# A change to a kernel

A Trainium2 kernel in Tile for eight cores. Each change is traced through the code before it is run; then its result is given, and at the end why.

## The inputs

From the reference program:

~~~python
D_MODEL = 2048
BATCH = 1
SEQ = 256
DEPTH = 1
CHUNK = 64
N_HEADS_M = 4
HEAD_DIM_M = 256
D_M = N_HEADS_M * HEAD_DIM_M
N_HEADS_SB = 8
HEAD_DIM_SB = 128
D_SB = N_HEADS_SB * HEAD_DIM_SB
CONV_W = 4
D_FF = 5632
D_PLE = 256
Q_BLOCK = 128
ALPHA = (2.0 * DEPTH) ** 0.25
BETA = (8.0 * DEPTH) ** -0.25
LN_EPS = 1e-5
NEG_BIG = -1e30
F_BIAS_LO = 3.0
F_BIAS_HI = 6.0
IN_COLS = 4 * D_M + 2 * N_HEADS_M + 3 * D_SB + 2 * D_MODEL
kernel_name = "hybrid_mlstm_stickbreaking_macaron_deepnorm"
_drawn_inputs = setup_float32
def setup_float32(seed: int = 0) -> dict:
    key = jax.random.key(0)
    ks = jax.random.split(key, 24)
    f32 = jnp.float32
    def nrm(k, shape, scale):
        return jax.random.normal(k, shape, f32) * scale
    col_scale = jnp.concatenate([
        jnp.ones((2 * D_M,), f32), jnp.full((D_M,), BETA, f32),
        jnp.ones((D_M + 2 * N_HEADS_M + 2 * D_SB,), f32), jnp.full((D_SB,), BETA, f32),
        jnp.ones((2 * D_MODEL,), f32)])
    f_bias = jnp.linspace(F_BIAS_LO, F_BIAS_HI, N_HEADS_M, dtype=f32)
    b_gates_m = jnp.concatenate([nrm(ks[5], (DEPTH, N_HEADS_M), 0.1),
                                 f_bias[None, :] + nrm(ks[6], (DEPTH, N_HEADS_M), 0.1)], axis=-1)
    return {
        "x": nrm(ks[0], (BATCH, SEQ, D_MODEL), 1.0),
        "p": nrm(ks[1], (DEPTH, BATCH, SEQ, D_PLE), 1.0),
        "ffn1_w1": nrm(ks[2], (DEPTH, D_MODEL, D_FF), D_MODEL ** -0.5),
        "ffn1_w3": nrm(ks[3], (DEPTH, D_MODEL, D_FF), D_MODEL ** -0.5),
        "ffn1_w2": nrm(ks[4], (DEPTH, D_FF, D_MODEL), BETA * D_FF ** -0.5),
        "ln1_g": 1.0 + nrm(ks[7], (DEPTH, D_MODEL), 0.02),
        "ln1_b": nrm(ks[8], (DEPTH, D_MODEL), 0.02),
        "w_in": nrm(ks[9], (DEPTH, D_MODEL, IN_COLS), D_MODEL ** -0.5) * col_scale,
        "b_gates_m": b_gates_m,
        "conv_m": nrm(ks[10], (DEPTH, CONV_W, 2 * D_M), CONV_W ** -0.5),
        "norm_m": 1.0 + nrm(ks[11], (DEPTH, D_M), 0.02),
        "w_up_m": nrm(ks[12], (DEPTH, D_M, D_MODEL), BETA * D_M ** -0.5),
        "w_up_sb": nrm(ks[13], (DEPTH, D_SB, D_MODEL), BETA * D_SB ** -0.5),
        "w_out": nrm(ks[14], (DEPTH, D_MODEL, D_MODEL), BETA * D_MODEL ** -0.5),
        "ln2_g": 1.0 + nrm(ks[15], (DEPTH, D_MODEL), 0.02),
        "ln2_b": nrm(ks[16], (DEPTH, D_MODEL), 0.02),
        "ffn2_w1": nrm(ks[17], (DEPTH, D_MODEL, D_FF), D_MODEL ** -0.5),
        "ffn2_w3": nrm(ks[18], (DEPTH, D_MODEL, D_FF), D_MODEL ** -0.5),
        "ffn2_w2": nrm(ks[19], (DEPTH, D_FF, D_MODEL), BETA * D_FF ** -0.5),
        "ln3_g": 1.0 + nrm(ks[20], (DEPTH, D_MODEL), 0.02),
        "ln3_b": nrm(ks[21], (DEPTH, D_MODEL), 0.02),
        "w_ple_gate": nrm(ks[22], (DEPTH, D_MODEL, D_MODEL), D_MODEL ** -0.5),
        "w_ple_proj": nrm(ks[23], (DEPTH, D_PLE, D_MODEL), D_PLE ** -0.5),
    }
def setup_float32(seed=0):
    import zlib
    import numpy as np
    out = dict(_drawn_inputs(seed))
    spreads = {}
    factors = {'ln1_g': 3.088,
     'ln1_b': 2.885,
     'norm_m': 8.0,
     'ln2_g': 3.022,
     'ln2_b': 3.196,
     'ln3_g': 3.201,
     'ln3_b': 3.073}
    for name, (base, spread) in spreads.items():
        noise = np.random.default_rng([zlib.crc32(name.encode()), seed]).standard_normal(out[name].shape)
        drawn = base * np.exp(spread * noise) if base else spread * noise
        out[name] = jnp.asarray(drawn.astype(out[name].dtype))
    for name, factor in factors.items():
        out[name] = (out[name] * factor).astype(out[name].dtype)
    return out
def setup_inputs():
    return {k: jnp.asarray(v).astype(jnp.bfloat16) for k, v in setup_float32(0).items()}
~~~

## The kernel

This version passes the check below. Parts that the changes do not touch are left out, as marked.

~~~python
from concourse import mybir
import concourse.bass as bass
from concourse.masks import make_identity
from concourse.replica_groups import get_cc_xor_peer_info
BF = mybir.dt.bfloat16
F32 = mybir.dt.float32
ACT = mybir.ActivationFunctionType
ALU = mybir.AluOpType
AX = mybir.AxisListType
ALPHA = 2.0 ** 0.25
EPS = 1e-5
VSUM = ((1, 1), (2, 1), (3, 0))
MERGE = ((1, 1), (2, 1))
ALL = ("core_a", "core_b", "hbm")
GROUPS = [list(range(8))]
def input_shard_spec():
    col = (None, None, ALL)
    row = (None, ALL, None)
    quad = (None, ("core_a", "core_b"), None)
    return {
        "ffn1_w1": col, "ffn1_w3": col, "ffn1_w2": quad,
        "ffn2_w1": col, "ffn2_w3": col, "ffn2_w2": quad,
        "w_up_m": col, "w_up_sb": col, "w_out": row,
        "w_ple_gate": col, "w_ple_proj": col,
    }
def kernel(tc, ins, outs):
    from contextlib import ExitStack
    with ExitStack() as es:
        _body(tc, ins, outs, es)
class Task:
    def __init__(self, gen, prio, r):
        self.gen, self.prio, self.r, self.req = gen, prio, r, None
class Sched:
    GAP = 0.15
    def __init__(self):
        self.ev, self.free, self.pool = {}, {}, {}
        self.tasks, self.end, self.cur, self.gate = [], 0.0, None, {}
    def fire(self, name, dt=0.0):
        self.ev[name] = self.end + dt
    def add_pool(self, kind, items):
        self.pool[kind] = [(0.0, it) for it in items]
    def get(self, kind):
        self.pool[kind].sort(key=lambda x: x[0])
        return self.pool[kind].pop(0)[1]
    def rel(self, kind, it):
        self.pool[kind].append((self.end, it))
    def spawn(self, gen, dt=0.2, prio=None):
        t = Task(gen, self.cur.prio if prio is None else prio, self.end + dt)
        self.tasks.append(t)
        self.advance(t, init=True)
# ... lines 51 to 75 left out
        for kind, n in needs.items():
# ... lines 77 to 106 left out
def _st(eng, dur, r=None, **needs):
    return (eng, dur, needs, r)
def _ev(*names):
    return ("ev", names)
def _body(tc, ins, outs, es):
    nc = tc.nc
    pid = nc.partition_id()
    ds = bass.ds
    V, S, G, T = nc.vector, nc.scalar, nc.gpsimd, nc.tensor
    ET = mybir.EngineType
    sch = Sched()
# ... lines 118 to 123 left out
    big = [xp.tile([128, 2, 8, 128], BF, name=f"big{h}") for h in range(2)]
    qb = [xp.tile([128, 2, 4, 128], BF, name=f"qb{h}") for h in range(2)]
    ydb = [xp.tile([128, 8, 256], BF, name=f"ydb{h}") for h in range(2)]
    xgb = [xp.tile([128, 2, 8, 128], BF, name=f"xgb{h}") for h in range(2)]
    hj1 = xp.tile([128, 256], BF, name="hj1")
    hj2 = [xp.tile([128, 128], BF, name=f"hj2{h}") for h in range(2)]
# ... lines 130 to 133 left out
    WINDOW = [8.0]
# ... lines 135 to 148 left out
    def a2a(dst, src):
        return exchange(dst, src, 1.46, rearrange="R p S f -> S p R f")
    def ag(dst, src, us=1.46, more=False):
        return exchange(dst, src, us, more, repeat="R p f -> S p R f")
    PB = "PE"
    sch.add_pool("ps", list(range(8)))
    sch.add_pool("f", list(range(8)))
    sch.add_pool("b", list(range(6)))
    def swap(mine, theirs, buf):
        sem = cc.sems[semi[0]]
        semi[0] += 1
        for arm in tc.SwitchCoreId([ET.Pool], n=128):
            peer = get_cc_xor_peer_info(arm.logical, 1, node_id_4=arm.node_id_4)
            cc.remote_dma(theirs(arm.logical % 2), mine(arm.logical % 2), remote_sem=sem, pid=peer.peer_pid,
                          routing_id=peer.peer_routing_id, dma_engine_mask=peer.peer_dma_mask)
        cc.wait_inc(sem, 16, acquire=[buf])
        start = min(max(clk[0], sch.end + 0.8), sch.end + 0.8 + 0.5 * WINDOW[0])
        clk[0] = max(clk[0], start) + 0.4
        return start + 0.8
    def psum(dt=F32):
        i = sch.get("ps")
        t = pp.tile([128, 512] if dt == F32 else [128, 1024], dt, tag=f"ps{i}", name=f"ps{i}")
        return i, t
    def ft(shape=(128, 256)):
        i = sch.get("f")
        return i, tp.tile(list(shape), F32, tag=f"f{i}", name=f"ft{i}", bufs=1)
    def bt_(shape=(128, 256)):
        i = sch.get("b")
        return i, tp.tile(list(shape), BF, tag=f"b{i}", name=f"bt{i}", bufs=1)
    def cpy(eng, out, in_):
        if eng is S:
            return S.copy(out, in_)
        return eng.tensor_copy(out, in_)
    S.preload_act_table_set("natural_log_exp_and_others")
    inflight = []
    def ld(name):
        sch.ev[name] = clk[0] + 1.55
    pending_gate = [None]
    def sync_after(i, p):
        tc.add_manual_dep(i.ins, p.ins.name, mybir.DependencyInfo(
            mybir.DependencyClass.Sync, mybir.DependencyReason.DATA), reason="bounded queue")
    def dma(out, in_, us):
        i = nc.sync.dma_start(out=out, in_=in_)
        clk[0] = max(clk[0], sch.end + 1.25) + 0.985 * us
        if pending_gate[0] is not None:
            for g in pending_gate[0].split():
                sync_after(i, sch.gate[g])
            pending_gate[0] = None
        tot = us
        for j, (p, d) in enumerate(reversed(inflight)):
            tot += d
            if tot > WINDOW[0] and j >= 2:
                sync_after(i, p)
                break
        inflight.append((i, us))
        return i
    x = ins["x"][0]
    xr = x.rearrange("(h p) d -> p h d", p=128)
    xin = wp.tile([128, 2, 2048], BF, tag="wu", name="xin")
    class FFN:
        pass
    def alloc_ffn(n):
        f = FFN()
        ta, tc_ = ("wA", "wC") if n == 1 else ("wC", "wA")
        f.a = wp.tile([128, 16, 704], BF, tag=ta, name="w1t")
        f.b = wp.tile([128, 16, 704], BF, tag="wB", name="w3t")
        f.c = wp.tile([128, 6, 2048], BF, tag=tc_, name="w2t") if n == 1 else None
        f.tl = wp.tile([128, 16, 128], BF, tag="wtl", name="wtl")
        f.w1 = ins[f"ffn{n}_w1"][0].rearrange("(k p) f -> p k f", p=128)
        f.w3 = ins[f"ffn{n}_w3"][0].rearrange("(k p) f -> p k f", p=128)
        f.w2 = ins[f"ffn{n}_w2"][0]
        return f
    def send_hj(buf, name, needs):
        yield _ev(needs)
        yield _st("G", 0.1)
        sch.ev[name] = swap(lambda a: buf[0:64, :], lambda a: buf[64:128, :], buf[:])
        sch.fire("sent_" + name)
    def load_g1(f, k, n=2):
        for k0 in range(k, k + 2, n):
            dma(f.a[:, k0:k0 + n, 0:384], f.w1[:, k0:k0 + n, 0:384], 0.3 * n)
            dma(f.b[:, k0:k0 + n, 0:384], f.w3[:, k0:k0 + n, 0:384], 0.3 * n)
            if n == 1:
                ld(f"ldk{k0}")
    def load_g2(f, k):
        dma(f.a[:, k:k + 4, 384:704], f.w1[:, k:k + 4, 384:704], 1.0)
        dma(f.b[:, k:k + 4, 384:704], f.w3[:, k:k + 4, 384:704], 1.0)
    def load_w2(f, n):
        w2r = f.w2.rearrange("(a j) d -> a j d", a=2)
        mine = w2r[ds(par, 1), 0:640].rearrange("a (k p) d -> p (a k) d", p=128)
        own, other = 256 * par, 256 - 256 * par
        for i, a in enumerate((par, 1 - par)):
            tl = w2r[ds(a, 1), 640:704].rearrange("a p (q c) -> p (a q) c", q=4)
            dma(f.c[64 * i:64 * i + 64, 5, 0:1024].rearrange("p (q c) -> p q c", q=4), tl[:, :, ds(own, 256)], 0.4)
        for q in range(4):
            for i, off in enumerate((other, own)):
                o = 512 * q + 256 * (1 - i)
                dma(f.c[:, 0:5, o:o + 256], mine[:, :, ds(off + 512 * q, 256)], 1.0)
            ld(f"w2{n}{q}")
    par, hd = pid % 2, pid // 2
    f1 = alloc_ffn(1)
    for c in range(8):
        dma(xin[:, :, 256 * c:256 * c + 256], xr[:, :, 256 * c:256 * c + 256], 0.4)
        ld(f"ldx{c}")
        load_g1(f1, 2 * c, 2 if c else 1)
        ld(f"ldg{c}")
    for k in range(0, 16, 4):
        load_g2(f1, k)
        ld(f"ldh{k // 4}")
    ld("g21")
    load_w2(f1, 1)
    zw = cp.tile([128, 512], BF, name="zw")
    V.memset(zw[:], 0.0)
    zb = zw[:, 0:128]
    ident = cp.tile([128, 128], BF, name="ident")
    make_identity(nc, ident[:])
    identh = cp.tile([128, 128], BF, name="identh")
    V.tensor_scalar_mul(identh[:], ident[:], 0.5)
    def const(shape, val, name, dt=F32):
        t = cp.tile(shape, dt, name=name)
        V.memset(t[:], val)
        return t
    def tri(src, name, dt, fill, base, cf, cm):
        t = cp.tile([128, 128], dt, name=name)
        G.affine_select(out=t[:], in_=src[:], compare_op=ALU.is_ge, fill=fill, base=base,
                        pattern=[[cf, 128]], channel_multiplier=cm)
        return t
    ones_n = const([128, 128], 1.0 / 2048.0, "ones_n")
    epsc = const([128, 1], EPS, "epsc")
# ... lines 277 to 285 left out
    strict = tri(onef, "strict", F32, 0.0, -1, 1, -1)
    base = par * 1024 + hd * 256
    prow = cp.tile([128, 128], BF, name="prow")
    V.memset(prow[:], 0.0)
    pin = ap_.tile([128, 2, 256], BF, name="pin")
    bg = cp.tile([1, 8], BF, name="bg")
    def load_params():
        q = G
        for i, nm in enumerate(("ln1_g", "ln1_b", "ln2_g", "ln2_b", "ln3_g", "ln3_b")):
            q.dma_start(out=prow[16 * i:16 * i + 16, :], in_=ins[nm][0].rearrange("(m p) -> m p", p=128))
        q.dma_start(out=prow[96:97, :], in_=ins["norm_m"][0:1, ds(pid * 128, 128)])
        for c in range(2):
            q.dma_start(out=prow[97 + 4 * c:101 + 4 * c, :], in_=ins["conv_m"][0][:, ds(base + 128 * c, 128)])
        q.dma_start(out=bg[:], in_=ins["b_gates_m"][0:1, :])
    load_params()
    sch.ev["params"] = 16.0
    bgd = cp.tile([1, 2], F32, name="bgd")
    pcol = cp.tile([128, 128], F32, name="pcol")
# ... lines 304 to 306 left out
    diag = cp.tile([128, 8, 128], BF, name="diag")
    pT = ap_.tile([128, 2, 256], BF, name="pT")
    xT = wp.tile([128, 16, 256], BF, tag="wo", name="xT")
    hT = ap_.tile([128, 5, 256], BF, name="hT")
    res = [ap_.tile([128, 16, 16], F32, name=f"res{h}") for h in range(2)]
    def setup_params():
# ... lines 313 to 319 left out
        yield _st("V", 0.15)
        V.tensor_copy(bgd[:, 0:1], bg[:, ds(hd, 1)])
        V.tensor_copy(bgd[:, 1:2], bg[:, ds(hd + 4, 1)])
        sch.spawn(diags())
    def p_transpose():
        yield _ev("sent_a2A", "pin")
        yield _st("P", 0.3, ps=1)
        ip, pst = psum(BF)
        for h in range(2):
            for kk in range(2):
                T.transpose(pst[:, kk * 256 + h * 128:kk * 256 + h * 128 + 128],
                            pin[:, h, kk * 128:kk * 128 + 128], ident[:])
        yield _st("S", 0.5)
        S.copy(pT[:].rearrange("p k t -> p (k t)"), pst[:, 0:512])
        sch.rel("ps", ip)
        sch.fire("pT", 0.2)
    def diags():
        for i in range(8):
            yield _st("G", 0.58)
            G.tensor_scalar_mul(diag[:, i, :], ident[:], pcol[:, 97 + i:98 + i])
        sch.fire("diag")
    def first_res():
        yield _ev("xT7")
        for h in range(2):
            yield _st("V", 0.2)
            V.tensor_scalar_mul(res[h][:], xT[:, :, ds(pid * 16 + 128 * h, 16)], ALPHA)
        sch.fire("res0")
    srcs = [None, None]
    def evac(out, in_, name):
        e = "S" if sch.free.get("S", 0) <= sch.free.get("V", 0) else "V"
        yield _st(e, 0.33)
        sch.gate["a" + name[1:]] = cpy(S if e == "S" else V, out, in_)
        sch.fire(name)
    def y_partial(h, q, n, passes):
        if q == 0:
            srcs[h] = xp.tile([128, 2, 8, 128], BF, tag=f"src{h}", name=f"src{h}")
        sv = srcs[h][:, q // 2].rearrange("p s (m t) -> p m s t", t=16)
        for hf in range(2):
# ... lines 358 to 365 left out
            def ev_(hf=hf, ip=ip, ps=ps):
                yield from evac(sv[:, 4 * (q % 2) + 2 * hf:4 * (q % 2) + 2 * hf + 2],
                                ps[:, 0:256].rearrange("p (m s t) -> p m s t", m=2, s=8),
                                f"y{n}{'AB'[h]}{2 * q + hf}")
                sch.rel("ps", ip)
            sch.spawn(ev_())
    def chain(h, idn, n):
        li = n - 1
        c = "AB"[h]
        arr = []
        for z_ in range(2):
            yield _ev(*[f"y{n}{c}{4 * z_ + i}" for i in range(4)])
            yield _st("G", 0.1)
            arr.append(exchange(big[h][:, z_], srcs[h][:, z_], 0.73, rearrange="R p S f -> S p R f"))
            sch.fire(f"sent_a{n}{c}{z_}")
        sch.fire(f"sent_a{n}{c}")
# ... lines 382 to 385 left out
        st = tp.tile([128, 64], F32, tag="st", name="st")
# ... lines 387 to 442 left out
        var = tp.tile([128, 32], F32, tag="var", name="var")
# ... lines 444 to 475 left out
    def send_x(h, n, z_, src, ib):
        c = "AB"[h]
        if (n, h, z_) == (1, 1, 0):
            yield _ev("sent_qk0")
        yield _st("G", 0.1)
        one = (n, h) in MERGE
        t = ag(xgb[h][:, z_], src, 0.73, more=one and z_ == 0)
        if z_:
            sch.rel("b", ib)
            sch.ev[f"x{n}{c}"] = t - (0.0 if one else 0.4)
            sch.fire(f"sent_x{n}{c}")
    def next_res(h, li, z3, iz, lb):
        yield _st("V", 0.34)
        V.tensor_tensor(res[h][:], z3, lb(), ALU.add)
        sch.rel("f", iz)
        yield _st("V", 0.34)
        V.tensor_scalar_mul(res[h][:], res[h][:], ALPHA)
        sch.fire(f"res{li + 1}{'AB'[h]}")
    def xgv(h, k):
        return xgb[h][:, k // 8, :, 16 * (k % 8):16 * (k % 8) + 16]
    def sigmoid(e, in_, n):
        d = 0.07 + n * 0.00104
        yield _st("V", d)
        V.tensor_scalar(e, in_, -1.0, 80.0, ALU.mult, ALU.min)
        yield _st("S", d)
        S.activation(e, e, ACT.Exp)
        yield _st("S", d)
        S.activation(e, e, ACT.Ln, bias=1.0)
        yield _st("S", d)
        S.activation(e, e, ACT.Exp, scale=-1.0)
    def silu_mul(out, p1, p3, np_, n, banks, name):
        d = 0.07 + n * 0.00104
        yield _st("V", 0.0, f=1)
        ie, ef = ft()
        e = ef[0:np_, 0:n]
        yield from sigmoid(e, p1, n)
        yield _st("V", d)
        V.tensor_tensor(e, p1, e, ALU.mult)
        yield _st("V", d)
        V.tensor_tensor(out, e, p3, ALU.mult)
        sch.rel("f", ie)
        for b in banks:
            sch.rel("ps", b)
        sch.fire(name)
    def up_tile(f, n, h, rhs, j):
        t0 = 128 * h
        nm = f"h{n}{'AB'[h]}{j}"
        yield _st("P", 1.06 if n == 1 or j == 5 else 0.53, ps=1)
        ip, ps = psum()
        if j == 5:
            for k in range(16):
                T.matmul(ps[:, 0:128], lhsT=f.tl[:, k, :], rhs=rhs(k), start=(k == 0), stop=(k == 15))
            sch.spawn(silu_mul(hj2[h][0:64, :], ps[0:64, 0:128], ps[64:128, 0:128], 64, 128, [ip], nm))
            return
        for i, w in enumerate((f.a, f.b)):
            if i == 1:
                yield _st("P", 1.06 if n == 1 else 0.53, r=0.0)
            for k in range(16):
                if k == 8 and n == 2:
                    yield _st("P", 0.53, r=0.0)
                T.matmul(ps[:, 128 * i:128 * i + 128], lhsT=w[:, k, 128 * j:128 * j + 128], rhs=rhs(k),
                         start=(k == 0), stop=(k == 15))
        sch.spawn(silu_mul(hT[:, j, t0:t0 + 128], ps[:, 0:128], ps[:, 128:256], 128, 128, [ip], nm))
    def w2out(f, n, h):
        c = "AB"[h]
        t0 = 128 * h
        yield _ev(*[f"h{n}{c}{j}" for j in range(5)], *(["y1A7"] if n == 1 and h else []))
        w, ci = f().c, 1 if n == 1 else 3
        hj = hj1[:, t0:t0 + 128] if n == 1 else hj2[h][:]
        srcs[h] = xp.tile([128, 2, 8, 128], BF, tag=f"src{h}", name=f"src{h}")
        for z_ in range(2):
            sv = srcs[h][:, z_].rearrange("p s (m t) -> p m s t", t=16)
            yield _ev(f"w2{n}{2 * z_}", f"w2{n}{2 * z_ + 1}")
            for i in range(4):
                q, joint = 2 * z_ + i % 2, i // 2
                if joint:
                    yield _ev(f"hj1" if n == 1 else f"hj2{h}")
                yield _st("P", 2 * (5 + joint) * 0.067, ps=1)
                ip, ps = psum()
                for mm in range(2):
                    o = ps[:, mm * 128:mm * 128 + 128]
                    c0 = 512 * q + 256 * (1 - joint) + 128 * mm
                    for k in range(5):
                        T.matmul(o, lhsT=w[:, k, c0:c0 + 128], rhs=hT[:, k, t0:t0 + 128], start=(k == 0),
                                 stop=(k == 4 and not joint))
                    if joint:
                        c0 = 256 * q + 128 * mm
                        T.matmul(o, lhsT=w[:, 5, c0:c0 + 128], rhs=hj, start=False, stop=True)
                def ev_(i=i, ip=ip, ps=ps, sv=sv, z_=z_, joint=joint):
                    m0 = 4 * (i % 2) + (2 * par if joint else 2 - 2 * par)
                    yield from evac(sv[:, ds(m0, 2)], ps[:, 0:256].rearrange("p (m s t) -> p m s t", m=2, s=8),
                                    f"y{ci}{c}{4 * z_ + i}")
                    sch.rel("ps", ip)
                sch.spawn(ev_())
        if h == 1:
            sch.fire("ffn1_done" if n == 1 else "w2B")
    def tails(f, n):
        yield _ev(f"g2{n}")
        for i, w in enumerate((f().a, f().b)):
            yield _st("V", 0.6)
            V.tensor_copy(f().tl[:, :, 64 * i:64 * i + 64], w[:, :, 640:704])
        sch.fire(f"tl{n}")
    def ffn1_g1():
        a, b = f1.a, f1.b
        bk = []
        def xcp(e, c, pst, half, ip, last):
            o = xT[:, 2 * c:2 * c + 2, :].rearrange("p k t -> p (k t)")
            yield _st(e, 0.3)
            cpy(V if e == "V" else S, o[:, 256 * half:256 * half + 256], pst[:, 256 * half:256 * half + 256])
            sch.fire(f"xT{c}{half}")
            if half == 1:
                sch.fire(f"xT{c}")
            if last:
                sch.rel("ps", ip)
        def xpose(c):
            yield _ev(f"ldx{c}")
            for kk in range(2):
                if kk == 0 or c == 0:
                    yield _st("P", 0.22 if c < 3 else 0.26, ps=1)
                    ip, pst = psum(BF)
                for h in range(2):
                    T.transpose(pst[:, kk * 256 + h * 128:kk * 256 + h * 128 + 128],
                                xin[:, h, (2 * c + kk) * 128:(2 * c + kk) * 128 + 128], ident[:])
                if c == 0:
                    sch.spawn(xcp("VS"[kk], c, pst, kk, ip, True))
            if c:
                sch.spawn(xcp("V", c, pst, 0, ip, False))
                sch.spawn(xcp("S", c, pst, 1, ip, True))
        def acc(k, js=range(3)):
            for j in js:
                for i, w in enumerate((a, b)):
                    T.matmul(bk[j][1][:, 256 * i:256 * i + 256], lhsT=w[:, k, 128 * j:128 * j + 128], rhs=xT[:, k, :],
                             start=False, stop=(k == 15 and i == 1))
        for j in range(3):
            yield _st("P", 0.27, ps=1)
            bk.append(psum())
            T.matmul(bk[j][1][:, 0:512], lhsT=zb, rhs=zw[:], start=True, stop=False)
        yield from xpose(0)
        for c in range(8):
            if c == 0:
                yield _ev("ldk0", "xT00")
                yield _st("P", 0.7)
                acc(0)
                yield from xpose(1)
                yield _ev("ldk1", "xT0")
                yield _st("P", 0.65)
                acc(1)
                continue
            if c < 7:
                yield from xpose(c + 1)
            yield _ev(f"ldg{c}", f"xT{c}", f"xT{c}0")
            if c == 7:
                break
            yield _st("P", (1.3, 1.53, 1.57)[min(c, 3) - 1])
            for k in (2 * c, 2 * c + 1):
                acc(k)
        def nm(j):
            yield from silu_mul(hT[:, j, :], bk[j][1][:, 0:256], bk[j][1][:, 256:512], 128, 256,
                                [bk[j][0]], f"h1A{j}")
            sch.fire(f"h1B{j}")
        for j in range(3):
            yield _st("P", 0.53)
            for k in (14, 15):
                acc(k, (j,))
            sch.spawn(nm(j))
        sch.fire("g1_done")
    def ffn1_g2(kind):
        yield _ev("g1_done")
        banks = []
        for g in range(4):
            ks = range(4 * g, 4 * g + 4)
            if kind == 5:
                yield _ev(f"tl1{g}")
                yield _st("P", 0.53, ps=0 if g else 1)
                if g == 0:
                    banks = [psum()]
                for k in ks:
                    T.matmul(banks[0][1][:, 0:256], lhsT=f1.tl[:, k, :], rhs=xT[:, k, :], start=(k == 0), stop=(k == 15))
                continue
            n = 256 if kind == 3 else 128
            yield _ev(f"ldh{g}")
            yield _st("P", 1.06 if kind == 3 else 0.53, ps=0 if g else 2)
            if g == 0:
                banks = [psum() for _ in range(2)]
            for k in ks:
                for i, w in enumerate((f1.a, f1.b)):
                    T.matmul(banks[i][1][:, 0:n], lhsT=w[:, k, 128 * kind:128 * kind + 128], rhs=xT[:, k, 0:n],
                             start=(k == 0), stop=(k == 15))
        def act():
            ids = [b[0] for b in banks]
            if kind == 5:
                pb = banks[0][1]
                yield from silu_mul(hj1[0:64, :], pb[0:64, 0:256], pb[64:128, 0:256], 64, 256, ids, "h1J")
                return
            yield from silu_mul(hT[:, kind, 0:n], banks[0][1][:, 0:n], banks[1][1][:, 0:n], 128, n, ids, f"h1A{kind}")
            if kind == 3:
                sch.fire("h1B3")
        sch.spawn(act())
        sch.fire(f"up_a{kind}")
    def tails1():
        for g in range(4):
            yield _ev(f"ldh{g}")
            for i, w in enumerate((f1.a, f1.b)):
                yield _st("V", 0.2)
                V.tensor_copy(f1.tl[:, 4 * g:4 * g + 4, 64 * i:64 * i + 64], w[:, 4 * g:4 * g + 4, 640:704])
            sch.fire(f"tl1{g}")
        sch.fire("mid")
    def ffn1_rest():
        xb = lambda k: xT[:, k, 128:256]
        yield _ev("up_a3", "up_a4", "up_a5")
        yield from up_tile(f1, 1, 1, xb, 4)
        sch.fire("up_done")
    w_in = ins["w_in"][0].rearrange("(k p) f -> p k f", p=128)
    wif8 = wp.tile([128, 16, 8], BF, name="wif8")
    wif = wp.tile([128, 16, 33], BF, name="wif")
    ws = wp.tile([128, 2, 16, 256], BF, tag="ws", name="ws")
    wsb = wp.tile([128, 3, 16, 128], BF, name="wsb")
    dma(wif8[:], w_in[:, :, 4096:4104], 0.9)
    ld("wif8")
    def ws_load(i, k):
        dma(ws[:, i, k:k + 4], w_in[:, k:k + 4, ds(base + 2048 * i, 256)], 0.8)
        if k == 12:
            ld(f"ws{i}")
    for k in (0, 4):
        ws_load(0, k)
    W = FFN()
    W.f2 = None
    def gated(name, gate):
        yield _ev("sent_" + name)
        pending_gate[0] = gate
        WINDOW[0] = 4.5
    def loads2():
        def wsb_load(i):
            off = (4104, 5128, 6152)[i]
            for k in range(0, 16, 4):
                dma(wsb[:, i, k:k + 4], w_in[:, k:k + 4, ds(pid * 128 + off, 128)], 0.73)
        def wg_load(i, ks):
            off = (7176, 9224)[i]
            for k in ks:
                dma(W.wg[:, i, k:k + 4], w_in[:, k:k + 4, ds(pid * 256 + off, 256)], 0.8)
            ld(f"wg{i}")
        yield _ev("up_done", "sent_a1A0")
        pending_gate[0] = "a1A3"
        WINDOW[0] = 4.5
        for k in (8, 12):
            ws_load(0, k)
        yield from gated("a1A", "a1A7")
        for k in range(0, 16, 4):
            ws_load(1, k)
        W.wg = wp.tile([128, 2, 16, 256], BF, tag="wA", name="wg")
        wg_load(0, range(0, 8, 4))
        yield from gated("x1A", "x1A")
        wg_load(0, range(8, 16, 4))
        wsb_load(0)
# ... lines 730 to 735 left out
        W.wu = wp.tile([128, 2, 8, 256], BF, tag="wu", name="wu")
# ... lines 737 to 741 left out
        W.wpp = wp.tile([128, 2, 256], BF, name="wpp")
# ... lines 743 to 746 left out
        W.wo = wp.tile([128, 2, 2048], BF, tag="wo", name="wo")
# ... lines 748 to 767 left out
        W.wpg = wp.tile([128, 16, 256], BF, tag="ws", name="wpg")
# ... lines 769 to 773 left out
        W.f2.c = wp.tile([128, 6, 2048], BF, tag="wA", name="w2t2")
        load_w2(W.f2, 2)
    pre = ap_.tile([128, 2, 260], BF, name="pre")
    carry = ap_.tile([1, 2], F32, name="carry")
    ucol = ap_.tile([128, 2], F32, name="ucol")
    vfull = ap_.tile([128, 2, 2, 128], BF, name="vfull")
    svt = ap_.tile([128, 2, 128], BF, name="svt")
    skT = ap_.tile([128, 256], BF, name="skT")
    sqT = [ap_.tile([128, 128], BF, name=f"sqT{h}") for h in range(2)]
    og = ap_.tile([128, 2, 128], F32, name="og")
    sg = [ap_.tile([128, 2, 256], F32, name=f"sg{h}") for h in range(2)]
    ysrc = [xp.tile([128, 2, 128], BF, name=f"ys{h}") for h in range(2)]
    def setup_mixer():
        yield _ev("mid")
        yield _st("V", 0.5)
        V.memset(wif[:], 0.0)
        V.memset(pre[:, :, 0:4], 0.0)
        yield _ev("wif8")
        yield _st("V", 0.2)
        V.tensor_copy(wif[:, :, 0:1], wif8[:, :, ds(hd, 1)])
        V.tensor_copy(wif[:, :, 32:33], wif8[:, :, ds(hd + 4, 1)])
        sch.fire("wif")
    def proj(h, w, ps):
        for k in range(16):
            T.matmul(ps, lhsT=w(k), rhs=xgv(h, k), start=(k == 0), stop=(k == 15))
    def conv_pre(h, ip, ps):
        t0 = 128 * h
        yield _st("V", 0.34)
        V.tensor_copy(pre[:, :, 4 + t0:4 + t0 + 128], ps[:, 0:256].rearrange("p (i t) -> p i t", i=2))
        sch.rel("ps", ip)
        sch.fire(f"pre{h}")
# ... lines 805 to 817 left out
    def vo_copy(h, ip, ps):
        yield _st("S", 0.3)
        S.copy(qb[h][:, ds(par, 1), 2:4, :].rearrange("p z a b -> p (z a b)"), ps[:, 0:256])
        sch.rel("ps", ip)
        sch.fire(f"vo{h}")
    def front_q(h):
        t0 = 128 * h
        yield _ev(f"x1{'AB'[h]}", "ws0")
        for i in range(2):
            yield _st("P", 1.06, ps=1 if i == 0 else 0)
            if i == 0:
                ip, ps = psum()
            proj(h, lambda k: ws[:, 0, k, 128 * i:128 * i + 128], ps[:, 128 * i:128 * i + 128])
        sch.spawn(conv_pre(h, ip, ps))
        yield _ev("ws1")
        yield _st("P", 1.06, ps=1)
        iv, pv = psum()
        proj(h, lambda k: ws[:, 1, k, 0:128], pv[:, 0:128])
        yield _ev(f"pre{h}", "diag")
        yield _st("P", 0.55, ps=1)
        ip, ps2 = psum()
        for i in range(2):
            for j in range(4):
                T.matmul(ps2[:, 128 * i:128 * i + 128], lhsT=diag[:, 4 * i + j, :],
                         rhs=pre[:, i, t0 + 1 + j:t0 + 1 + j + 128], start=(j == 0), stop=(j == 3))
        sch.spawn(conv_silu(h, ip, ps2))
        yield _st("P", 1.06)
        proj(h, lambda k: ws[:, 1, k, 128:256], pv[:, 128:256])
        sch.spawn(vo_copy(h, iv, pv))
        if h == 1:
            sch.fire("ws_done")
    def front_g(h):
        yield _ev(f"x1{'AB'[h]}", "wif")
        yield _st("P", 1.06, ps=1)
        ip, ps = psum()
        proj(h, lambda k: wif[:, k, :], ps[0:33, 0:128])
        sch.spawn(gates_if(h, ip, ps))
    def gates_if(h, ip, ps):
        g4 = tp.tile([1, 6, 128], F32, tag="g4", name="g4", bufs=1)
# ... lines 857 to 906 left out
    def front_sb(h):
        t0 = 128 * h
        yield _ev(f"x1{'AB'[h]}", "wsbqk")
        for i in range(2):
            yield _st("P", 1.06, ps=1 if i == 0 else 0)
            if i == 0:
                ip, ps = psum()
            proj(h, lambda k: wsb[:, i, k, :], ps[:, 128 * i:128 * i + 128])
        def cps():
            yield _st("S", 0.2)
            S.mul(sqT[h][:], ps[:, 0:128], 128.0 ** -0.5)
            yield _st("V", 0.2)
            V.tensor_copy(skT[:, t0:t0 + 128], ps[:, 128:256])
            sch.rel("ps", ip)
            sch.fire(f"sqk{h}")
        sch.spawn(cps())
        yield _ev("wsb")
        yield _st("P", 1.06, ps=1)
        iv, pv = psum()
        proj(h, lambda k: wsb[:, 2, k, :], pv[:, 0:128])
        def cpv():
            yield _st("S", 0.2, b=1)
            ib, vT = bt_()
            S.copy(vT[:, 0:128], pv[:, 0:128])
            sch.rel("ps", iv)
            yield _st("P", 0.07, ps=1)
            it, pst = psum(BF)
            T.transpose(pst[:, 0:128], vT[:, 0:128], ident[:])
            sch.rel("b", ib)
            yield _st("S", 0.2)
            S.copy(svt[:, h, :], pst[:, 0:128])
            sch.rel("ps", it)
            sch.fire(f"sv{h}")
        sch.spawn(cpv())
    def sb_attn(h):
        yield _ev(f"sqk{h}")
        n = h + 1
        w = 128 * n
        d = 0.07 + w * 0.00104
        yield _st("P", 0.07 * n, ps=1)
        ip, ps = psum()
        for s_ in range(n):
            T.matmul(ps[:, 128 * s_:128 * s_ + 128], lhsT=skT[:, 128 * s_:128 * s_ + 128], rhs=sqT[h][:], start=True, stop=True)
        yield _st("S", d, f=2)
        i1, t1 = ft()
        i2, sp = ft()
        S.activation(t1[:, 0:w], ps[:, 0:w], ACT.Abs)
        yield _st("S", d)
        S.activation(t1[:, 0:w], t1[:, 0:w], ACT.Exp, scale=-1.0)
        yield _st("S", d)
        S.activation(t1[:, 0:w], t1[:, 0:w], ACT.Ln, bias=1.0)
        yield _st("V", d)
        V.scalar_tensor_tensor(sp[:, 0:w], ps[:, 0:w], 0.0, t1[:, 0:w], ALU.max, ALU.add)
        sch.rel("ps", ip)
        sch.rel("f", i1)
        dg = slice(128 * h, 128 * h + 128)
        yield _st("V", 0.2)
        V.tensor_tensor(sp[:, dg], sp[:, dg], strict[:], ALU.mult)
        yield _st("P", 0.4 + 0.7 * h, ps=1)
        ip, pe = psum()
        for s_ in range(n):
            o = pe[:, 128 * s_:128 * s_ + 128]
            T.matmul(o, lhsT=skT[:, 128 * s_:128 * s_ + 128], rhs=sqT[h][:], start=True, stop=False)
            if s_ == h:
                T.matmul(o, lhsT=ident[:], rhs=negm[:], start=False, stop=False)
            for s2 in range(s_ + 1, n):
                T.matmul(o, lhsT=negones[:], rhs=sp[:, 128 * s2:128 * s2 + 128], start=False, stop=False)
            T.matmul(o, lhsT=ntri[:], rhs=sp[:, 128 * s_:128 * s_ + 128], start=False, stop=True)
        sch.rel("f", i2)
        yield _st("S", d, b=1)
        ib, att = bt_()
        S.activation(att[:, 0:w], pe[:, 0:w], ACT.Exp)
        sch.rel("ps", ip)
        sch.fire(f"att{h}")
        yield _ev(f"att{h}", f"sv{h}")
        yield _st("P", 0.15, ps=1)
        ip, py = psum()
        for s_ in range(n):
            T.matmul(py[:, 0:128], lhsT=svt[:, s_, :], rhs=att[:, 128 * s_:128 * s_ + 128], start=(s_ == 0), stop=(s_ == n - 1))
        sch.rel("b", ib)
        yield _st("S", 0.2)
        sch.gate[f"ysb{h}"] = S.copy(ysrc[h][:, 1, :], py[:, 0:128])
        sch.rel("ps", ip)
        sch.fire(f"ysb{h}")
    def m_attn(h):
# ... lines 992 to 994 left out
        def vpart():
            yield _st("P", 0.14, ps=1)
            it, pst = psum(BF)
            for c in range(2):
                T.transpose(pst[:, 128 * c:128 * c + 128], qb[h][:, 0, 2 + c, :], ident[:])
            yield _st("S", 0.3)
            S.copy(vfull[:, h].rearrange("p c t -> p (c t)"), pst[:, 0:256])
            sch.rel("ps", it)
            sch.fire(f"vf{h}")
            yield from sigmoid(og[:, h, :], qb[h][:, 1, ds(par + 2, 1), :].rearrange("p a t -> p (a t)"), 128)
            sch.fire(f"og{h}")
        sch.spawn(vpart())
        yield _st("P", 0.14 * n, ps=1)
        ip, ps = psum()
# ... lines 1009 to 1016 left out
        iP, P = bt_()
# ... lines 1018 to 1031 left out
        hh = tp.tile([128, 2, 2, 128], BF, tag="hh", name="hh", bufs=1)
# ... lines 1033 to 1040 left out
        def floor_term():
            yield _st("V", 0.2)
            V.scalar_tensor_tensor(em[:, 128:256], pn[:, 0:128], -1.0, em[:, 0:128], ALU.mult, ALU.max)
            yield _st("V", 0.2)
            V.tensor_tensor(em[:, 128:256], em[:, 128:256], pn[:, 0:128], ALU.max)
            sch.rel("ps", ip)
            yield _st("V", 0.2)
            V.scalar_tensor_tensor(em[:, 128:256], em[:, 128:256], EPS, em[:, 128:256], ALU.mult, ALU.mult)
            sch.fire(f"dn{h}")
        sch.spawn(floor_term(), dt=0.0)
# ... lines 1051 to 1088 left out
    def ggates(h):
        for i in range(2):
            yield _ev(f"wg{i}", f"x1{'AB'[h]}")
            for c in range(2):
                for g in range(2):
                    yield _st("P", 0.53, ps=0 if c + g else 1)
                    if c + g == 0:
                        ip, ps = psum()
                    for k in range(8 * g, 8 * g + 8):
                        T.matmul(ps[:, 128 * c:128 * c + 128], lhsT=W.wg[:, i, k, 128 * c:128 * c + 128], rhs=xgv(h, k),
                                 start=(k == 0), stop=(k == 15))
            def sgt(i=i, ip=ip, ps=ps):
                yield from sigmoid(sg[h][:, i], ps[:, 0:256], 256)
                sch.rel("ps", ip)
                sch.fire(f"gg{h}{i}")
            sch.spawn(sgt())
        if h == 1:
            sch.fire("gates_done")
    def back(h):
        yield _ev(f"y{h}", *(["gg00", "gg01"] if h == 0 else []))
        yd = ydb[h][:].rearrange("p r (i t) -> p r i t", i=2)
        t12, ids = [], []
        for i in range(2):
            yield _st("P", 1.06, ps=1)
            ip, pu = psum()
            for c in range(2):
                for r in range(8):
                    T.matmul(pu[:, 128 * c:128 * c + 128], lhsT=W.wu[:, i, r, 128 * c:128 * c + 128],
                             rhs=yd[:, r, i, :], start=(r == 0), stop=(r == 7))
            def mulg(i=i, ip=ip, pu=pu):
                yield _ev(f"gg{h}{i}", f"wu{h}{i}", *([f"mul{h}"] if i else []))
                yield _st("V", 0.34, f=1)
                it, t = ft()
                ids.append(it)
                t12.append(t)
                V.tensor_tensor(t[:], pu[:, 0:256], sg[h][:, i], ALU.mult)
                sch.rel("ps", ip)
                sch.fire(f"mul{h}")
                if i == 1:
                    yield _st("V", 0.34, b=1)
                    W.mg = bt_()
                    V.tensor_tensor(W.mg[1][:], t12[0][:], t12[1][:], ALU.add)
                    for it in ids:
                        sch.rel("f", it)
                    sch.fire(f"mg{h}")
            sch.fire(f"wu{h}{i}", 0.2)
            sch.spawn(mulg())
        yield _ev(f"mg{h}", "wo")
        ib, mg = W.mg
        for q in range(4):
            yield from y_partial(h, q, 2, lambda m: [
                (W.wo[:, k, 128 * m:128 * m + 128], mg[:, 128 * k:128 * k + 128]) for k in range(2)])
        sch.rel("b", ib)
    def up2(h):
        yield _ev("g12", f"x2{'AB'[h]}")
        for j in (0, 1, 2, 3, 5, 4):
            if j == 3:
                yield _ev("g22")
            if j == 5:
                yield _ev("tl2")
            yield from up_tile(W.f2, 2, h, lambda k: xgv(h, k), j)
    ppj = ap_.tile([128, 2, 256], F32, name="ppj")
    def pproj():
        yield _ev("pT")
        for h in range(2):
            yield _st("P", 0.27, ps=1)
            ip, ps = psum()
            for k in range(2):
                T.matmul(ps[:, 0:256], lhsT=pT[:, k, 128 * h:128 * h + 128], rhs=W.wpp[:, k, :], start=(k == 0), stop=(k == 1))
            def cp_(h=h, ip=ip, ps=ps):
                yield _st("S", 0.3)
                S.copy(ppj[:, h, :], ps[:, 0:256])
                sch.rel("ps", ip)
                if h == 1:
                    sch.fire("ppj")
            sch.spawn(cp_())
    def ple(h):
        yield _ev(f"x3{'AB'[h]}", "wpg", "ppj", "st3B")
        tok = slice(128 * h, 128 * h + 128)
        xk = xgb[h][:].rearrange("p z r (t k) -> p z (r t) k", k=8)
        yield _st("V", 0.25, b=2)
        ix, xs = bt_((128, 2, 128))
        io, os_ = bt_()
        V.tensor_copy(xs[:].rearrange("p c t -> p t c"),
                      xk[:, ds(pid // 4, 1), :, ds(pid % 4 * 2, 2)].rearrange("p z t c -> p (z t) c"))
        tx = sch.end + 0.2
        def colhalf(c, ip, ps, px):
            yield _ev("sgt")
            yield _st("S", 0.2, f=1)
            ie, ef = ft()
            e = ef[:, 0:128]
            S.activation(e, ps[:, 0:128], ACT.Sigmoid)
            sch.rel("ps", ip)
            yield _st("V", 0.2)
            V.tensor_tensor(e, ppj[:, h, 128 * c:128 * c + 128], e, ALU.mult)
            yield _st("V", 0.2)
            sch.gate[f"o{h}{c}"] = V.tensor_tensor(os_[:, 128 * c:128 * c + 128], px[1][:, 128 * c:128 * c + 128], e, ALU.add)
            if c == 1:
                sch.rel("ps", px[0])
            sch.rel("f", ie)
            sch.fire(f"o{h}{c}")
        pss = []
        for z_ in range(2):
            for c in range(2):
                yield _st("P", 0.54, ps=0 if z_ else 1, r=0.0)
                if z_ == 0:
                    pss.append(psum())
                for k in range(8 * z_, 8 * z_ + 8):
                    T.matmul(pss[c][1][:, 0:128], lhsT=xk[:, z_, :, k % 8], rhs=W.wpg[:, k, 128 * c:128 * c + 128],
                             start=(k == 0), stop=(k == 15))
                if z_ and c == 0:
                    yield _st("P", 0.14, ps=1, r=tx)
                    px = psum(BF)
                    for cc_ in range(2):
                        T.transpose(px[1][:, 128 * cc_:128 * cc_ + 128], xs[:, cc_, :], ident[:])
                    sch.rel("b", ix)
                if z_:
                    sch.spawn(colhalf(c, pss[c][0], pss[c][1], px))
        od = big[h][:].rearrange("p z r c -> p (z r c)").rearrange("p (r c) -> p r c", r=8)
        if h == 0:
            yield _ev("o00", "o01")
            yield _st("G", 0.1)
            ag(od, os_[:])
        for c in range(2 * h):
            yield _ev(f"o{h}{c}")
            yield _st("G", 0.1)
            ag(od[:, :, 128 * c:128 * c + 128], os_[:, 128 * c:128 * c + 128], 0.73)
        sch.rel("b", io)
        if h == 0:
            yield _ev("o11")
        out_i = nc.sync.dma_start(out=outs[0][0][tok, :].rearrange("t (r c) -> t r c", r=8), in_=od)
        if h == 0:
            sync_after(out_i, sch.gate["o11"])
        if h == 1:
            sch.fire("all_done")
    def warm():
        def burst():
            yield _st("P", 0.4, ps=1, idle=0.3)
            ip, ps = psum()
            for i in range(6):
                T.matmul(ps[:, 0:128], lhsT=ident[:], rhs=ident[:], start=True, stop=True)
            sch.rel("ps", ip)
        yield ("t", 2.0)
        for _ in range(4):
            yield from burst()
        yield _ev("sent_a1A")
        while "all_done" not in sch.ev:
            yield from burst()
    sch.run([
        loads2(), setup_params(), setup_mixer(), first_res(), tails1(), tails(lambda: W.f2, 2),
        chain(0, identh, 1), chain(1, identh, 1),
        send_hj(hj1, "hj1", "h1J"), send_hj(hj2[0], "hj20", "h2A5"), send_hj(hj2[1], "hj21", "h2B5"), chain(0, ident, 2), chain(1, ident, 2),
        chain(0, identh, 3), chain(1, identh, 3),
        m_attn(0), sb_attn(0), back(0), m_attn(1), sb_attn(1), back(1),
        w2out(lambda: f1, 1, 0), ffn1_g1(), ffn1_g2(3), ffn1_g2(4), ffn1_g2(5), ffn1_rest(), w2out(lambda: f1, 1, 1),
        front_q(0), front_g(0), front_q(1), front_sb(0), front_g(1), ggates(0), front_sb(1), ggates(1),
        ple(1), up2(0), up2(1), w2out(lambda: W.f2, 2, 0), p_transpose(), pproj(), w2out(lambda: W.f2, 2, 1), ple(0), warm(),
    ])
    print("estimated", sch.end)
~~~

## The check

Each version is built for the chip and then run in the instruction-level simulator with its race detector on. The run must end, and the outputs must be finite and agree with the reference within bounds. A version can fail by a data race, a semaphore race, a deadlock, NaN or inf, wrong values, a read of memory that it has not written, or a refusal by the build. The simulator fills memory that was never written with NaN and refuses most reads of bytes that still belong to an earlier tile. Tile gives a tile its slot at its first write; tiles of one tag take their slots in the order in which the code first writes them, while other ready work may be reordered; a deadlock over slots is found when the kernel is built.

## Change 1, to the kernel above

~~~diff
--- before.py
+++ after.py
@@ -225,24 +225,27 @@
         sch.fire("sent_" + name)
     def load_g1(f, k, n=2):
         for k0 in range(k, k + 2, n):
-            dma(f.a[:, k0:k0 + n, 0:384], f.w1[:, k0:k0 + n, 0:384], 0.3 * n)
-            dma(f.b[:, k0:k0 + n, 0:384], f.w3[:, k0:k0 + n, 0:384], 0.3 * n)
+            dma(f.a[:, k0:k0 + n, 0:320], f.w1[:, k0:k0 + n, 0:320], 0.25 * n)
+            dma(f.b[:, k0:k0 + n, 0:320], f.w3[:, k0:k0 + n, 0:320], 0.25 * n)
             if n == 1:
                 ld(f"ldk{k0}")
     def load_g2(f, k):
-        dma(f.a[:, k:k + 4, 384:704], f.w1[:, k:k + 4, 384:704], 1.0)
-        dma(f.b[:, k:k + 4, 384:704], f.w3[:, k:k + 4, 384:704], 1.0)
+        dma(f.a[:, k:k + 4, 320:704], f.w1[:, k:k + 4, 320:704], 1.2)
+        dma(f.b[:, k:k + 4, 320:704], f.w3[:, k:k + 4, 320:704], 1.2)
+    def col(j):
+        return slice(128 * j + 64 * (j > 1), 128 * j + 64 * (j > 1) + 128)
     def load_w2(f, n):
         w2r = f.w2.rearrange("(a j) d -> a j d", a=2)
-        mine = w2r[ds(par, 1), 0:640].rearrange("a (k p) d -> p (a k) d", p=128)
+        mine = [w2r[ds(par, 1), r0:r1].rearrange("a (k p) d -> p (a k) d", p=128) for r0, r1 in ((0, 256), (320, 704))]
         own, other = 256 * par, 256 - 256 * par
         for i, a in enumerate((par, 1 - par)):
-            tl = w2r[ds(a, 1), 640:704].rearrange("a p (q c) -> p (a q) c", q=4)
+            tl = w2r[ds(a, 1), 256:320].rearrange("a p (q c) -> p (a q) c", q=4)
             dma(f.c[64 * i:64 * i + 64, 5, 0:1024].rearrange("p (q c) -> p q c", q=4), tl[:, :, ds(own, 256)], 0.4)
         for q in range(4):
             for i, off in enumerate((other, own)):
                 o = 512 * q + 256 * (1 - i)
-                dma(f.c[:, 0:5, o:o + 256], mine[:, :, ds(off + 512 * q, 256)], 1.0)
+                dma(f.c[:, 0:2, o:o + 256], mine[0][:, :, ds(off + 512 * q, 256)], 0.4)
+                dma(f.c[:, 2:5, o:o + 256], mine[1][:, :, ds(off + 512 * q, 256)], 0.6)
             ld(f"w2{n}{q}")
     par, hd = pid % 2, pid // 2
     f1 = alloc_ffn(1)
@@ -533,7 +536,7 @@
             for k in range(16):
                 if k == 8 and n == 2:
                     yield _st("P", 0.53, r=0.0)
-                T.matmul(ps[:, 128 * i:128 * i + 128], lhsT=w[:, k, 128 * j:128 * j + 128], rhs=rhs(k),
+                T.matmul(ps[:, 128 * i:128 * i + 128], lhsT=w[:, k, col(j)], rhs=rhs(k),
                          start=(k == 0), stop=(k == 15))
         sch.spawn(silu_mul(hT[:, j, t0:t0 + 128], ps[:, 0:128], ps[:, 128:256], 128, 128, [ip], nm))
     def w2out(f, n, h):
@@ -570,10 +573,10 @@
         if h == 1:
             sch.fire("ffn1_done" if n == 1 else "w2B")
     def tails(f, n):
-        yield _ev(f"g2{n}")
+        yield _ev(f"g1{n}")
         for i, w in enumerate((f().a, f().b)):
             yield _st("V", 0.6)
-            V.tensor_copy(f().tl[:, :, 64 * i:64 * i + 64], w[:, :, 640:704])
+            V.tensor_copy(f().tl[:, :, 64 * i:64 * i + 64], w[:, :, 256:320])
         sch.fire(f"tl{n}")
     def ffn1_g1():
         a, b = f1.a, f1.b
@@ -601,88 +604,85 @@
             if c:
                 sch.spawn(xcp("V", c, pst, 0, ip, False))
                 sch.spawn(xcp("S", c, pst, 1, ip, True))
-        def acc(k, js=range(3)):
+        def acc(k, js=range(2)):
             for j in js:
                 for i, w in enumerate((a, b)):
-                    T.matmul(bk[j][1][:, 256 * i:256 * i + 256], lhsT=w[:, k, 128 * j:128 * j + 128], rhs=xT[:, k, :],
+                    T.matmul(bk[j][1][:, 256 * i:256 * i + 256], lhsT=w[:, k, col(j)], rhs=xT[:, k, :],
                              start=False, stop=(k == 15 and i == 1))
-        for j in range(3):
-            yield _st("P", 0.27, ps=1)
+        def tail(c):
+            yield _ev(f"tl1{c}")
+            yield _st("P", 0.27)
+            for k in (2 * c, 2 * c + 1):
+                T.matmul(bk[2][1][:, 0:256], lhsT=f1.tl[:, k, :], rhs=xT[:, k, :], start=(k == 0), stop=(k == 15))
+        for j in range(2):
+            yield _st("P", 0.27, ps=2 - j)
             bk.append(psum())
             T.matmul(bk[j][1][:, 0:512], lhsT=zb, rhs=zw[:], start=True, stop=False)
+        bk.append(psum())
         yield from xpose(0)
         for c in range(8):
             if c == 0:
                 yield _ev("ldk0", "xT00")
-                yield _st("P", 0.7)
+                yield _st("P", 0.5)
                 acc(0)
                 yield from xpose(1)
                 yield _ev("ldk1", "xT0")
-                yield _st("P", 0.65)
+                yield _st("P", 0.45)
                 acc(1)
+                yield from tail(0)
                 continue
             if c < 7:
                 yield from xpose(c + 1)
             yield _ev(f"ldg{c}", f"xT{c}", f"xT{c}0")
             if c == 7:
                 break
-            yield _st("P", (1.3, 1.53, 1.57)[min(c, 3) - 1])
+            yield _st("P", (0.87, 1.02, 1.05)[min(c, 3) - 1])
             for k in (2 * c, 2 * c + 1):
                 acc(k)
+            yield from tail(c)
         def nm(j):
             yield from silu_mul(hT[:, j, :], bk[j][1][:, 0:256], bk[j][1][:, 256:512], 128, 256,
                                 [bk[j][0]], f"h1A{j}")
             sch.fire(f"h1B{j}")
-        for j in range(3):
+        for j in range(2):
             yield _st("P", 0.53)
             for k in (14, 15):
                 acc(k, (j,))
             sch.spawn(nm(j))
         sch.fire("g1_done")
+        yield from tail(7)
+        ps = bk[2][1]
+        sch.spawn(silu_mul(hj1[0:64, :], ps[0:64, 0:256], ps[64:128, 0:256], 64, 256, [bk[2][0]], "h1J"))
     def ffn1_g2(kind):
         yield _ev("g1_done")
-        banks = []
+        n = 128 if kind == 4 else 256
         for g in range(4):
-            ks = range(4 * g, 4 * g + 4)
-            if kind == 5:
-                yield _ev(f"tl1{g}")
-                yield _st("P", 0.53, ps=0 if g else 1)
-                if g == 0:
-                    banks = [psum()]
-                for k in ks:
-                    T.matmul(banks[0][1][:, 0:256], lhsT=f1.tl[:, k, :], rhs=xT[:, k, :], start=(k == 0), stop=(k == 15))
-                continue
-            n = 256 if kind == 3 else 128
             yield _ev(f"ldh{g}")
-            yield _st("P", 1.06 if kind == 3 else 0.53, ps=0 if g else 2)
+            yield _st("P", n * 0.00415, ps=0 if g else 2)
             if g == 0:
                 banks = [psum() for _ in range(2)]
-            for k in ks:
+            for k in range(4 * g, 4 * g + 4):
                 for i, w in enumerate((f1.a, f1.b)):
-                    T.matmul(banks[i][1][:, 0:n], lhsT=w[:, k, 128 * kind:128 * kind + 128], rhs=xT[:, k, 0:n],
+                    T.matmul(banks[i][1][:, 0:n], lhsT=w[:, k, col(kind)], rhs=xT[:, k, 0:n],
                              start=(k == 0), stop=(k == 15))
         def act():
-            ids = [b[0] for b in banks]
-            if kind == 5:
-                pb = banks[0][1]
-                yield from silu_mul(hj1[0:64, :], pb[0:64, 0:256], pb[64:128, 0:256], 64, 256, ids, "h1J")
-                return
-            yield from silu_mul(hT[:, kind, 0:n], banks[0][1][:, 0:n], banks[1][1][:, 0:n], 128, n, ids, f"h1A{kind}")
-            if kind == 3:
-                sch.fire("h1B3")
+            yield from silu_mul(hT[:, kind, 0:n], banks[0][1][:, 0:n], banks[1][1][:, 0:n], 128, n,
+                                [b[0] for b in banks], f"h1A{kind}")
+            if kind < 4:
+                sch.fire(f"h1B{kind}")
         sch.spawn(act())
         sch.fire(f"up_a{kind}")
     def tails1():
-        for g in range(4):
-            yield _ev(f"ldh{g}")
+        for c in range(8):
+            yield _ev(f"ldg{c}")
             for i, w in enumerate((f1.a, f1.b)):
-                yield _st("V", 0.2)
-                V.tensor_copy(f1.tl[:, 4 * g:4 * g + 4, 64 * i:64 * i + 64], w[:, 4 * g:4 * g + 4, 640:704])
-            sch.fire(f"tl1{g}")
+                yield _st("V", 0.13)
+                V.tensor_copy(f1.tl[:, 2 * c:2 * c + 2, 64 * i:64 * i + 64], w[:, 2 * c:2 * c + 2, 256:320])
+            sch.fire(f"tl1{c}")
         sch.fire("mid")
     def ffn1_rest():
         xb = lambda k: xT[:, k, 128:256]
-        yield _ev("up_a3", "up_a4", "up_a5")
+        yield _ev("up_a2", "up_a3", "up_a4")
         yield from up_tile(f1, 1, 1, xb, 4)
         sch.fire("up_done")
     w_in = ins["w_in"][0].rearrange("(k p) f -> p k f", p=128)
@@ -1141,8 +1141,8 @@
         sch.rel("b", ib)
     def up2(h):
         yield _ev("g12", f"x2{'AB'[h]}")
-        for j in (0, 1, 2, 3, 5, 4):
-            if j == 3:
+        for j in (0, 1, 5, 2, 3, 4):
+            if j == 2:
                 yield _ev("g22")
             if j == 5:
                 yield _ev("tl2")
@@ -1240,7 +1240,7 @@
         send_hj(hj1, "hj1", "h1J"), send_hj(hj2[0], "hj20", "h2A5"), send_hj(hj2[1], "hj21", "h2B5"), chain(0, ident, 2), chain(1, ident, 2),
         chain(0, identh, 3), chain(1, identh, 3),
         m_attn(0), sb_attn(0), back(0), m_attn(1), sb_attn(1), back(1),
-        w2out(lambda: f1, 1, 0), ffn1_g1(), ffn1_g2(3), ffn1_g2(4), ffn1_g2(5), ffn1_rest(), w2out(lambda: f1, 1, 1),
+        w2out(lambda: f1, 1, 0), ffn1_g1(), ffn1_g2(2), ffn1_g2(3), ffn1_g2(4), ffn1_rest(), w2out(lambda: f1, 1, 1),
         front_q(0), front_g(0), front_q(1), front_sb(0), front_g(1), ggates(0), front_sb(1), ggates(1),
         ple(1), up2(0), up2(1), w2out(lambda: W.f2, 2, 0), p_transpose(), pproj(), w2out(lambda: W.f2, 2, 1), ple(0), warm(),
     ])
~~~

### Trace

1. The hunks, in order.
- `load_g1` takes columns 0:320 of `f.a` and `f.b`, and `load_g2` takes 320:704. `col(j)` is new. `load_w2` makes `mine` a list of two row ranges, takes the tail from rows 256:320, and fills `f.c` blocks 0:2 and 2:5 with two DMAs.
- `up_tile` uses `col(j)`.
- `tails` waits on `g1{n}` and copies columns 256:320.
- `ffn1_g1` keeps two accumulating banks plus a third for the tail, with `tail(c)` per chunk and `h1J` spawned there.
- `ffn1_g2` serves kinds 2, 3 and 4; kind 5 goes.
- `tails1` has eight steps. `ffn1_rest` waits on `up_a2..4`.
- `up2` order is 0, 1, 5, 2, 3, 4. The `sch.run` list follows.

2. Do the column tiles still cover 704 columns once each? `col(0)` is 0:128 and `col(1)` is 128:256. `col(2)` adds 64, giving 320:448; then come 448:576 and 576:704. The tail is 256:320. The union is 0:704 with no overlap. Loads of 0:320 and 320:704 also meet exactly.

3. Does `w2` pair with that order? The shard has 1408 rows, viewed as a=2, j=704. `mine[0]` is rows 0:256, k=2, going to blocks 0 and 1. `mine[1]` is rows 320:704, 384 rows, k=3, going to blocks 2, 3 and 4. In `w2out`, `lhsT=w[:, k, ...]` meets `hT[:, k, ...]`, so block 2 (rows 320:448) meets `col(2)`. Block 5 holds rows 256:320 of `par` on partitions 0:64 and of `1 - par` on 64:128. `hj` holds this core's product on 0:64, and the peer's arrives on 64:128. Both use the 256:320 features, so the sums match. Source and destination shapes are [128, 2, 256] and [128, 3, 256]; all five blocks and both 256-column halves of every q are written.

4. Who writes the bytes that `tails1` reads? The copy is `w[:, 2 * c:2 * c + 2, 256:320]` after `ldg{c}`. `load_g1(f1, 2 * c, ...)` writes exactly those two k planes up to column 320. For c=0 it issues two single-plane loads; `ldg0` comes after both. These DMAs are issued before `sch.run`, so the copy depends on them. Trips 0, 3 and 7 fill planes 0-1, 6-7 and 14-15 for both i halves, so `tl` is full at the end.

5. Does `tail(c)` read before its copy? It does `yield _ev(f"tl1{c}")`, fired after both copies. It also reads `xT[:, k, :]` for 2c and 2c+1. For c=0 the preceding event is `"xT0"`, after `"xT00"`, so both halves are written. For c=1 to 6 the events are `xT{c}` and `xT{c}0`. For c=7 the loop waits on them before `break`, and `tail(7)` runs later. The k sequence is 0,1 then 2,3 up to 14,15, each once; start is at 0 and stop at 15.

6. Could the new group lose its sums to another `start`? The third `bk.append(psum())` is a separate index of the eight banks. Only `[:, 0:256]` of it is used, by one group, so its `start` clears only its own bank; the Trainium skill's PSUM page says the clear covers the whole 2 KiB bank in the written quadrants. Banks 0 and 1 begin with the 512-wide zero matmul and thereafter use `start=False`, so two halves share them without a second clear.

7. Is the bank count safe? `ps=2 - j` asks for 2, then 1, and the second trip is followed by two `psum()` calls. With one bank left the second would pop an empty list. At this point the pool is eight banks, one is taken by trip 0, and the printed early user `warm` returns its bank at once and starts at 2.0. `setup_params` is partly left out, but it would have to hold five banks to matter. No printed line does that.

8. Can banks deadlock later? After `g1_done`, three kinds want two each, six in all, while the three `bk` banks may still be held: nine against eight. But banks 0 and 1 return through `silu_mul`, which needs only an f slot. Bank 2 needs `tail(7)`, which takes no bank and waits on V copies from already issued loads. Waiting kinds proceed afterwards; `ldh0..3` are all set before the run.

9. Which waits went with the removed kind 5? `tl1{g}` is now read by `tail`, `up_a5` is no longer awaited, and `h1J` is still fired, by the spawned `silu_mul`. Its operands are the same 0:64 and 64:128 PSUM halves of one bank, only one tensor input from PSUM per instruction. `h1A2`, `h1A3`, `h1A4`, `h1B2` and `h1B3` are fired by `act`; `h1B4` by `up_tile`. So `w2out` finds all five for each half. `mid` is still fired.

10. `up_done` no longer implies that the tail matmuls were issued. Can `f1.tl`, tag `wtl`, or `f1.a` be replaced too early? `loads2` also awaits `sent_a1A0`; `chain` needs `y1A0..3`; evacuations 2 and 3 are joint and need `hj1`, hence `h1J`, hence `tail(7)`. All `f1.tl` reads therefore precede the second FFN's tile.

11. Second FFN: `tails` now awaits `g12`. The body of that load is partly left out, but `up2` already took `g12` as leave to read tiles from `load_g1`, and the tail's 256:320 lies inside it. Tile 2 now starts at 320, and `up2` awaits `g22` at `j == 2`, the third-last group, before any `load_g2` column is read. `tl2` precedes j=5. `hj2` is sent earlier, but the Pool order is the same on every core.

12. Do the added PE waits close a cycle? `tail(0)` on PE needs V copies, which need DMA only; V's `xcp` needs transposes issued earlier on PE. Every dependency points to an earlier issue.

13. No fault was found. The riskiest new access is `tail(c)` reading `f1.tl` in the middle of the load stream; `yield _ev(f"tl1{c}")` with Tile's tracked dependency closes it. The residual risk is the unseen bank use at start-up. The forecast is that the check passes.

Verdict before the run: it passes the check (chance of passing: 88 in 100).

### Result

The version read memory that it had not written, or went out of bounds.

~~~text
concourse.bass_interp.WorkerFailure: Worker process crashed during simulation: 1 (exit code 1), 2 (exit code 1), 3 (exit code 1), 4 (exit code 1), 5 (exit code 1), 6 (exit code 1), 7 (exit code 1), 8 (exit code 1)
Worker 1 raised RuntimeError: Attempt to read data for sbuf tensor xT_246 (id: 43) accessed memory that's partially uninitialized
(The other workers' errors are in this exception's `raised`, and on stderr.)
~~~

## Trying a fix

The message says that a read of `xT` met bytes not yet written. Every chunk is copied in two halves: `xcp("V", c, pst, 0, ...)` fires `xT70` and `xcp("S", c, pst, 1, ...)` fires `xT71` and `xT7`. `first_res` waits only for `xT7`, the half on S, yet its `V.tensor_scalar_mul(res[h][:], xT[:, :, ...])` reads all 16 planes. `xpose(7)` is also issued before `ffn1_g1` waits for `xT6` and `xT60`, so both V copies may still be unissued. The new `tails1` copies on V start with `ldg{c}` and likely delay those copies, so `first_res` is emitted ahead of one. This repair makes `first_res` wait for both halves of chunks 6 and 7; earlier chunks are awaited before `xpose(7)`. The readers `acc`, `tail` and `ffn1_g2` already wait for the halves that they read.

~~~diff
--- before.py
+++ after.py
@@ -343,5 +343,5 @@
         sch.fire("diag")
     def first_res():
-        yield _ev("xT7")
+        yield _ev("xT6", "xT60", "xT7", "xT70")
         for h in range(2):
             yield _st("V", 0.2)
~~~

With the four events awaited, every write of `xT` is issued before `first_res` reads it, and Tile then orders the read after those writes. The copies never wait for `res`, so the wait closes no cycle. What remains is a fault hidden behind this one, in the moved tail, the earlier `hj2` exchange or the left-out loads of the second FFN; the traced indices and bank counts hold, so that weighs little. Chance of passing: 86 in 100.

The patched version passed the check.

The pass confirms that `first_res` needed more than `xT7`; the patched version was not run on a chip. It cures the fault and keeps the whole change, giving up only an earlier start of `first_res`. That the `tails1` copies caused the late emission rests on left-out scheduler lines. The quoted `xcp("V", c, pst, 0, ...)` serves c > 0; chunk 0 uses `"VS"[kk]`.

## Why change 1 failed

Tile orders accesses as the code emits them, so no dependency makes a read wait for a write emitted later. An event fired by one engine's half says nothing of the other half, which is a separate task. A chip would be harmed too: `res` would take stale bytes of the unwritten plane into the residual. In the kernel before the change the same `_ev("xT7")` stood; only the emission order of its schedule protected it.

The trace in hindsight. No step visited `first_res`. Step 5 came closest: it noted that for c=1 to 6 "the events are `xT{c}` and `xT{c}0`", which shows that one event does not cover both halves, yet the other readers of `xT` were not checked for the same pair. Step 12 asserted that every dependency points to an earlier issue. That was false for `first_res`, whose read of `xT` was issued before a copy that it needs.

The printed code was enough to see the hole in the waits. Whether the new schedule would actually interleave the tasks that way was harder to compute, with the scheduler partly left out.

Step 13 was wrong to find no fault and to place the residual risk in bank use at start-up; the fault was in a reader that the diff leaves alone. Step 7 has a slip in its count, with no effect on the result: after trip 0 takes one of eight banks, others would have to hold six, not five, for the `psum()` after the loop to find the pool empty.

To carry over. When a change shifts load between engines in a kernel whose emission order follows estimated times, check each reader of a tile that separate tasks write in parts, including readers the diff does not touch. Its waits, direct or through other events, or else the emission order of the schedule, must put it after the issue of every part that it reads.
